# A change to a kernel

A Trainium2 kernel in raw Bass. Each change is traced through the code before it is run; then its result is given, and at the end why.

## The inputs

From the reference program:

~~~python
D_MODEL = 2048
BATCH = 1
SEQ = 256
DEPTH = 4
N_MIXERS = 4
N_SSD = (DEPTH + 3) // 4
N_FOX = (DEPTH + 2) // 4
N_MLA = (DEPTH + 1) // 4
N_S5 = DEPTH // 4
ALPHA = (2.0 * DEPTH) ** 0.25
BETA = (8.0 * DEPTH) ** -0.25
LN_EPS = 1e-5
RMS_EPS = 1e-6
Q_BLOCK = 128
SSD_EXPAND = 2
SSD_D_INNER = SSD_EXPAND * D_MODEL
SSD_HEADDIM = 64
SSD_HEADS = SSD_D_INNER // SSD_HEADDIM
SSD_GROUPS = 8
SSD_STATE = 128
SSD_CONV = 4
SSD_CHUNK = 128
SSD_CONV_DIM = SSD_D_INNER + 2 * SSD_GROUPS * SSD_STATE
SSD_IN_DIM = SSD_D_INNER + SSD_CONV_DIM + SSD_HEADS
DT_PROJ_SCALE = 0.1
FOX_HEADS = 16
FOX_HEAD_DIM = D_MODEL // FOX_HEADS
FOX_WIDTH = FOX_HEADS * FOX_HEAD_DIM
FOX_IN_DIM = 4 * FOX_WIDTH + FOX_HEADS
FGATE_PROJ_SCALE = 0.1
MLA_HEADS = 16
MLA_Q_RANK = 512
MLA_KV_RANK = 512
MLA_NOPE = 128
MLA_ROPE = 64
MLA_V = 128
MLA_WIDTH = MLA_HEADS * MLA_V
MLA_IN_DIM = MLA_Q_RANK + MLA_KV_RANK + MLA_ROPE + MLA_WIDTH
ROPE_BASE = 10000.0
S5_WIDTH = D_MODEL
S5_GROUP = 16
def setup_inputs(seed=0):
    out = dict(first_inputs(seed))
    for name, value in second_inputs(seed + 1).items():
        if name != "x":
            out[name + "_2"] = value
    return out
def setup_inputs(seed=0):
    import zlib
    import numpy as np
    out = dict(_drawn_inputs(seed))
    spreads = {}
    factors = {'ssd_conv_b': 5.59,
     'ssd_norm_w': 8.0,
     'mla_q_norm': 8.0,
     'mla_kv_norm': 8.0,
     's5_lambda_re': 64.0,
     's5_lambda_im': 64.0,
     's5_log_step': 64.0,
     's5_b_re': 64.0,
     's5_b_im': 64.0,
     's5_c_re': 64.0,
     's5_c_im': 64.0,
     's5_d': 6.666,
     's5_w_glu': 2.892,
     's5_b_glu': 8.0,
     'g_mix_2': 3.149,
     'diff_lambda_2': 4.531,
     'diff_subln_2': 5.566,
     'g_cross_2': 8.0,
     'g_mem_2': 8.0,
     'g_ffn_2': 4.094,
     'conv_b_2': 28.654,
     'g_final_2': 7.703}
    for name, (base, spread) in spreads.items():
        noise = np.random.default_rng([zlib.crc32(name.encode()), seed]).standard_normal(out[name].shape)
        drawn = base * np.exp(spread * noise) if base else spread * noise
        out[name] = jnp.asarray(drawn.astype(out[name].dtype))
    for name, factor in factors.items():
        out[name] = (out[name] * factor).astype(out[name].dtype)
    return out
~~~

## The kernel

This version passes the check below. Parts that the changes do not touch are left out, as marked.

~~~python
from contextlib import ExitStack
import numpy as np
import concourse.bass as bass
from concourse import mybir
F32 = mybir.dt.float32
F32R = mybir.dt.float32r
I32 = mybir.dt.int32
ACT = mybir.ActivationFunctionType
ALU = mybir.AluOpType
AX = mybir.AxisListType
P = 128
T = 256
TT = T // P
D = 2048
KC = D // P
# ... lines 16 to 19 left out
LEAD = 3
# ... lines 21 to 37 left out
def weight_stream(w):
    stream = np.zeros((SLOTS, P, SLOT), np.float32)
    at = [0]
# ... lines 41 to 50 left out
    def columns(m, *ranges, rows=D):
        for r in range(0, rows, 4 * P):
            put(*[(m, r, 4, c, n) for c, n in ranges])
    def rows(m, r, k):
        for c in range(0, D, N):
# ... lines 56 to 73 left out
    for b in range(5):
        for h in range(4 * b, min(4 * b + 4, FOX_HEADS)):
            columns(w["fox_w_in"], *[(i * D + h * P, P) for i in range(4)])
            if h == 0:
                narrow(w["fox_w_in"][:, 4 * D:])
# ... lines 79 to 119 left out
    for r in range(0, D, 4 * P):
# ... lines 121 to 153 left out
C_ID, C_TRI, C_TRIQ, C_ONES = 0, 128, 256, 384
# ... lines 155 to 159 left out
CONSTS = C_NHALF + 64
def shape_constants():
    c = np.zeros((P, CONSTS), np.float32)
    p = np.arange(P)
    c[:, C_ID:C_ID + P] = np.eye(P)
# ... lines 165 to 186 left out
def arrays(w):
# ... lines 188 to 191 left out
    con, hot, add = shape_constants()
    taps = np.concatenate([one["ssd_conv_w"], one["ssd_conv_b"][None]]).reshape(5, 48, P).transpose(2, 0, 1)
    ff = np.concatenate([one["conv_w_2"], one["conv_b_2"][None]]).reshape(4, 44, P).transpose(2, 0, 1)
    return {
        "stream": weight_stream(one),
        "x": one["x"],
        "con": con,
# ... lines 199 to 211 left out
        "s5_b": np.stack([one[k].reshape(64, P, 16).transpose(1, 0, 2).reshape(P, 1024)
                          for k in ("s5_b_re", "s5_b_im")], 1).reshape(P, D),
        "s5_c": np.stack([one[k].transpose(0, 2, 1).reshape(64, P, 16).transpose(1, 0, 2).reshape(P, 1024)
                          for k in ("s5_c_re", "s5_c_im")], 1).reshape(P, D),
# ... lines 216 to 224 left out
class At:
    def __init__(self, first, step=0, it=None):
        self.first, self.step, self.it = first, step, it
    def plus(self, k):
        return At(self.first + k, self.step, self.it)
    def over(self, k):
        assert self.step % k == 0
        return At(self.first // k, self.step // k, self.it)
    def times(self, k):
        return At(self.first * k, self.step * k, self.it)
    def value(self):
        return self.first if self.it is None else self.it * self.step + self.first
def wait(engine, sem, at, k=0):
    at = at.plus(k) if isinstance(at, At) else At(at + k)
    if at.it is not None:
        assert at.step + at.first > 0
        engine.wait_ge(sem, at.value())
    elif at.first > 0:
        engine.wait_ge(sem, at.first)
class Claims:
    def __init__(self):
        self.used, self.local, self.step, self.it = [0, 0], [0, 0], (0, 0), None
    def loop(self, it, step, start=1):
        self.it, self.step, self.local, self.start = it, step, [0, 0], start
# ... lines 249 to 252 left out
    def claim(self, pair):
        if self.it is None:
            self.used[pair] += 1
            return At(self.used[pair] - 1)
        self.local[pair] += 1
        return At(self.used[pair] - self.start * self.step[pair] + self.local[pair] - 1, self.step[pair], self.it)
# ... lines 259 to 261 left out
def program(nc, a, keep):
    def sb(name, shape, dt=F32, within=keep):
        return within.enter_context(nc.sbuf_tensor(name, shape, dt))
    def sem(name):
        return keep.enter_context(nc.semaphore(name))
    acc = sb("acc", [P, TT, D])
    XH = sb("XH", [P, KC, T], F32R)
    XL = sb("XL", [P, KC, T], F32R)
# ... lines 270 to 273 left out
    gain = sb("gain", [P, D])
    offs = sb("offs", [P, D])
    con = sb("con", [P, CONSTS])
# ... lines 277 to 292 left out
    ident = con[:, C_ID:C_ID + P]
    tri = con[:, C_TRI:C_TRI + P]
    triq = con[:, C_TRIQ:C_TRIQ + P]
    ones = con[:, C_ONES:C_ONES + P]
    mask = con[:, C_MASK:C_MASK + 384]
    iota = con[:, C_IOTA:C_IOTA + T]
    with ExitStack() as s:
        src = sb("src", [P, TT, D], within=s)
# ... lines 301 to 328 left out
    with ExitStack() as s:
# ... lines 330 to 369 left out
        with ExitStack() as s2:
            toep = sb("toep", [P, 16, 384], within=s2)
            with ExitStack() as s3:
                rows2 = sb("rows2", [P, D], within=s3)
# ... lines 374 to 379 left out
            cprob = toep_row[:, 0:D].rearrange("p (h q k) -> p h q k", h=MEM_HEADS, q=TT)
            cprobT = toep_row[:, D:2 * D].rearrange("p (h n) -> p h n", h=MEM_HEADS)
# ... lines 382 to 418 left out
    banks = keep.enter_context(nc.psum_tensor("banks", [P, 8, N], F32))
    bank = [banks[:, i, :] for i in range(8)]
    pairs = [(bank[0], bank[1]), (bank[2], bank[3])]
    COPIES = 32
    acs_dram = nc.dram_tensor("acs_scratch", [SSD_HEADS, T], F32, kind="Internal").ap()
    cum_dram = nc.dram_tensor("cum_scratch", [FOX_HEADS, T], F32, kind="Internal").ap()
    turns_dram = nc.dram_tensor("turns_scratch", [16, P, T], F32, kind="Internal").ap()
    rvec_dram = nc.dram_tensor("rvec_scratch", [COPIES, MIX_HEADS, N], F32, kind="Internal").ap()
    raw_loaded = [sem(f"raw_loaded{i}") for i in range(RING)]
    hi_ready = sem("hi_ready")
    lo_ready = sem("lo_ready")
    slots_used = sem("slots_used")
    free = [sem("pair0_free"), sem("pair1_free")]
    params_loaded = sem("params_loaded")
    ident_loaded = sem("ident_loaded")
    x_loaded = [sem(f"x_loaded{tt}") for tt in range(TT)]
    norm_loaded = sem("norm_loaded")
    src_ready = sem("src_ready")
    xt_done = sem("xt_done")
    xh_ready = sem("xh_ready")
    xl_ready = sem("xl_ready")
    half_done = sem("half_done")
    pow_asked = sem("pow_asked")
    pow_done = sem("pow_done")
    act_asked = sem("act_asked")
    act_done = sem("act_done")
    pe_asked = sem("pe_asked")
    kpeT_done = sem("kpeT_done")
    nat_ready = sem("nat_ready")
    head_nat = sem("head_nat")
    lat_done = sem("lat_done")
# ... lines 450 to 581 left out
    def split_high(act, n, early=False):
        if n.it is None and (n.first >= SLOTS or (n.first in EARLY and not early)):
            return
        wait(act, raw_loaded[n.first % RING], n.over(RING).times(16), 16)
        wait(act, slots_used, n, 1 - PARTS)
        at = slice(0, slot_width(n))
        nc.scalar.activation(WH[:, n.first % PARTS, at], raw[:, n.first % RING, at], ACT.Copy).then_inc(hi_ready, 1)
    def split_low(dve, n, early=False):
        if n.it is None and (n.first >= SLOTS or (n.first in EARLY and not early)):
            return
        wait(dve, hi_ready, n, 1)
        at = slice(0, slot_width(n))
        nc.vector.tensor_tensor(WL[:, n.first % RING, at], raw[:, n.first % RING, at],
                                WH[:, n.first % PARTS, at].bitcast(F32), ALU.subtract).then_inc(lo_ready, 1)
# ... lines 596 to 599 left out
    def low_in_halves(pool, n):
# ... lines 601 to 603 left out
        for lo in (0, half):
            at = slice(lo, lo + half)
# ... lines 606 to 608 left out
    def products(pe, n, chunks, width, pair, first, last, xh=XH, xl=XL, k0=0, cols=None, done=True, only=None,
                 tts=range(TT)):
        wait(pe, lo_ready, n, 1)
        place, low = n.first % PARTS, n.first % RING
        wh = WH[:, place, 0:chunks * width].rearrange("p (k n) -> p k n", k=chunks)
        wl = WL[:, low, 0:chunks * width].rearrange("p (k n) -> p k n", k=chunks)
        lo, hi = cols or (0, width)
        for k in only or range(chunks):
            for tt in tts:
                out = pairs[pair][tt][:, lo:hi]
                at = slice(tt * P, tt * P + P)
                start, stop = first and k == 0, last and k == chunks - 1
                nc.tensor.matmul(out, xh[:, k0 + k, at], wh[:, k, lo:hi], start=start, stop=False)
                nc.tensor.matmul(out, xh[:, k0 + k, at], wl[:, k, lo:hi], start=False, stop=False)
                ins = nc.tensor.matmul(out, xl[:, k0 + k, at], wh[:, k, lo:hi], start=False, stop=stop)
        if done:
            ins.then_inc(slots_used, 1)
        return ins
    def products_across(pe, n, pair, s, ks=range(4)):
# ... lines 628 to 631 left out
        for k in ks:
            for c in range(4):
                out = banks[:, 2 * pair + c // 2, (c % 2) * T:(c % 2) * T + T]
                at = slice(c * P, c * P + P)
# ... lines 636 to 641 left out
    def out_products_of(pe, claims, n, c, pair, chunks=4, first=0):
        wait(pe, free[pair], claims.claim(pair))
        products(pe, n.plus(c), chunks, N, pair, True, True, YH, YL, k0=first)
    def begin_half(pe, claims, slot, chunks, begun, c, upto):
        if begun[c] == 0 and c % 2 == 0:
            wait(pe, free[c // 2], claims.claim(c // 2))
        half_products(pe, At(slot + c), chunks, bank[c][:, :], 0, range(begun[c], upto))
        begun[c] = upto
    def last_products(pe, claims, slot, i, source, chunks=4, begun=(0, 0, 0, 0), turn_second=None, beside=None):
        for tt in range(TT):
            for c in range(4):
# ... lines 653 to 658 left out
                if c % 2 == 0 and (tt or not begun[c]):
                    wait(pe, free[c // 2], claims.claim(c // 2))
                rest = range(0 if tt else begun[c], chunks)
                half_products(pe, At(slot + c), chunks, bank[c][:, :], tt, rest).then_inc(slots_used if tt else half_done, 1)
                if tt == 1 and c == 2 and i is not None:
                    turn_groups(pe, i, source, 0, 2)
        if i is not None:
            turn_groups(pe, i, source, 2, 4)
    def half_products(pe, n, chunks, out, tt, ks):
# ... lines 668 to 671 left out
        at = slice(tt * P, tt * P + P)
# ... lines 673 to 677 left out
    def first_products(pe, claims, n, width, pair, i, source, ends=True):
        wait(pe, free[pair], claims.claim(pair))
        for s in range(2):
            pe.wait_ge(xl_ready, 8 * i + s + 1)
            products(pe, n.plus(s), 4, width, pair, s == 0, False, k0=4 * s, tts=(0,), done=False)
        turn_groups(pe, i, source, 4, 6)
        for s in range(2):
            pe.wait_ge(xl_ready, 8 * i + 4 + s + 1)
            products(pe, n.plus(s), 4, width, pair, s == 0, False, k0=4 * s, tts=(1,))
            turn_groups(pe, i, source, 6 + s, 7 + s)
        pe.wait_ge(xl_ready, 8 * i + 7)
        products(pe, n.plus(2), 4, width, pair, False, False, k0=8)
# ... lines 690 to 695 stand in the diff
            dve.wait_ge(half_done, half_count[0])
        else:
            dve.wait_ge(slots_used, slot + c + 1)
        at = acc[:, tt, c * N:c * N + N]
        ins = nc.vector.tensor_tensor(at, at, bank[c][:, :], ALU.add)
        if c % 2:
            ins.then_inc(free[c // 2], 1)
        dve.drain()
        nc.vector.bn_stats(stats[:, tt, c, :], at)
    half_count = [0]
    def add_out(dve, n, c, pair):
        wait(dve, slots_used, n, c + 1)
        for tt in range(TT):
            at = acc[:, tt, c * N:c * N + N]
            ins = nc.vector.tensor_tensor(at, at, pairs[pair][tt][:, :], ALU.add)
        ins.then_inc(free[pair], 1)
    def evacuate(act, dst, pair, n, width=N):
        wait(act, slots_used, n, 1)
        for tt in range(TT):
            ins = nc.scalar.activation(dst[:, tt, 0:width], pairs[pair][tt][:, 0:width], ACT.Copy)
        ins.then_inc(free[pair], 1)
# ... lines 717 to 723 left out
        place, low = n.first % PARTS, n.first % RING
        wh = WH[:, place, :].rearrange("p (k n) -> p k n", k=KC)
        wl = WL[:, low, :].rearrange("p (k n) -> p k n", k=KC)
        for k in range(KC):
            nc.tensor.matmul(out, wh[:, k, :], XH[:, k, :], start=k == 0, stop=False)
            nc.tensor.matmul(out, wl[:, k, :], XH[:, k, :], start=False, stop=False)
            ins = nc.tensor.matmul(out, wh[:, k, :], XL[:, k, :], start=False, stop=k == KC - 1)
        ins.then_inc(slots_used, 1)
    def keep_busy(pe, out, count):
        for _ in range(count):
            nc.tensor.transpose(out, ident, ident)
    def turn_groups(pe, i, source, lo, hi):
# ... lines 736 to 743 stand in the diff
            for k in range(4):
                ins = nc.tensor.transpose(bank[4 + q % 4][:, k * P:k * P + P],
                                          rows_of(source, tt, slice((c + k) * P, (c + k + 1) * P)), ident)
            ins.then_inc(xt_done, 1)
    def turn_high(act, i, lo=0, hi=8):
        for q in range(lo, hi):
            tt, c = q // 4, 4 * (q % 4)
            if i == 5:
                act.wait_ge(slots_used, CKV_SLOT + 2 * (q % 4) + 2)
            act.wait_ge(xt_done, 8 * i + q + 1)
            nc.scalar.activation(XH[:, c:c + 4, tt * P:tt * P + P],
                                 bank[4 + q % 4][:, :].rearrange("p (k t) -> p k t", k=4), ACT.Copy).then_inc(xh_ready, 1)
    def turn_low(dve, i, lo=0, hi=8):
        for q in range(lo, hi):
            tt, c = q // 4, 4 * (q % 4)
            dve.wait_ge(xh_ready, 8 * i + q + 1)
            at = (slice(None), slice(c, c + 4), slice(tt * P, tt * P + P))
            nc.vector.tensor_tensor(XL[at], bank[4 + q % 4][:, :].rearrange("p (k t) -> p k t", k=4),
                                    XH[at].bitcast(F32), ALU.subtract).then_inc(xl_ready, 1)
    def scale_residual(dve):
        for tt in range(TT):
            nc.vector.tensor_scalar(acc[:, tt, :], acc[:, tt, :], ALPHA, None, ALU.mult)
        dve.drain()
    turn_after = {0: 0, 1: 0, 2: 1, 3: 2, 4: 3, 5: 5, 6: 6, 7: 7}
    HALVES = [(tt, slice(h * D // 2, (h + 1) * D // 2)) for tt in range(TT) for h in range(2)]
    def statistics(dve, source, c):
        dve.drain()
        for tt in range(TT):
            nc.vector.bn_stats(stats[:, tt, c, :], source[:, tt, c * N:c * N + N])
    def last_out(dve, slot, i, norm, begun=False, low_second=None, beside=None):
# ... lines 774 to 784 left out
        if i is not None:
            turn_low(dve, i, 0, 2)
        add_half(dve, slot, 1, 3)
        norm(dve, 1)
        if i is not None:
            turn_low(dve, i, 2, 6)
            dve.wait_ge(lo_ready, slot + 3 + LEAD)
            split_low(dve, At(slot + 3 + LEAD))
            turn_low(dve, i, 6, 7)
            split_low(dve, At(slot + 4 + LEAD), True)
            turn_low(dve, i, 7, 8)
    def last_splits(act, slot, i, begun=False):
# ... lines 797 to 799 left out
        if i is not None:
            turn_high(act, i, 0, 2)
        split_high(act, At(slot + 2 + LEAD))
        if i is not None:
            turn_high(act, i, 2, 4)
        split_high(act, At(slot + 3 + LEAD))
        if i is not None:
            turn_high(act, i, 4, 6)
            split_high(act, At(slot + 4 + LEAD), True)
            turn_high(act, i, 6, 8)
    def aggregate(dve, tt, of=stats):
# ... lines 811 to 813 left out
    def layer_norm(r):
        def norm(dve, tt):
# ... lines 816 to 819 left out
            for at in halves:
                nc.vector.scalar_tensor_tensor(acc[:, tt, at], acc[:, tt, at], mv[:, tt, 0:1], gain[:, at],
# ... lines 822 to 824 left out
            for at in halves:
                nc.vector.scalar_tensor_tensor(acc[:, tt, at], acc[:, tt, at], powout[:, tt:tt + 1], offs[:, at],
# ... lines 827 to 830 left out
    def rms_norm(r, source, target):
        def norm(dve, tt, of=stats):
            aggregate(dve, tt, of)
            one = slice(tt, tt + 1)
# ... lines 835 to 845 left out
    def power(pool, count, lo=0, hi=TT):
        wait(pool, pow_asked, count)
        nc.gpsimd.tensor_tensor(powout[:, lo:hi], powin[:, lo:hi], con[:, C_NHALF:C_NHALF + hi - lo],
                                ALU.pow).then_inc(pow_done, 1)
    def norm_powers(pool, slot=None, r=None):
        for tt in range(TT):
# ... lines 852 to 867 left out
    def ssd_tensor(pe, claims):
        def turn_rows():
            pe.wait_ge(dt_rows, 1)
            for i, rows in enumerate((dtT, acsT, eaT)):
                for c in range(TT):
                    at = (i * TT + c) * 64
                    ins = nc.tensor.transpose(bank[6][:, at:at + 64], rows[:, c * P:c * P + P], ident[0:64, 0:64])
            ins.then_inc(dt_turned, 1)
        def turn_out(g):
            wait(pe, normed, g, 1)
            for k in range(4):
                for tt in range(TT):
                    ins = nc.tensor.transpose(bank[6 + k // 2][:, (k % 2) * T + tt * P:(k % 2) * T + tt * P + P],
                                              yn[:, tt, k * P:k * P + P], ident)
            ins.then_inc(yt_done, 1)
        def turn_half(g, tt):
            wait(pe, normed, g, 1 + tt)
            for k in range(4):
                ins = nc.tensor.transpose(bank[6 + k // 2][:, (k % 2) * T + tt * P:(k % 2) * T + tt * P + P],
                                          yn[:, tt, k * P:k * P + P], ident)
# ... lines 888 to 897 left out
        def group(g, n, first, last):
            wait(pe, free[1], claims.claim(1))
            for s in range(4):
                products(pe, n.plus(s), 4, N, 1, s == 0, s == 3, k0=4 * s)
# ... lines 902 to 905 left out
            wait(pe, free[0], claims.claim(0))
            products(pe, n.plus(4), 4, N, 0, True, False)
# ... lines 908 to 913 left out
            for k in range(6):
                for tt in range(TT):
                    source = natx[:, tt, k * P:k * P + P] if k < 4 else natbc[:, tt, (k - 4) * P:(k - 3) * P]
                    ins = nc.tensor.transpose(bank[4 + k // 2][:, (k % 2) * T + tt * P:(k % 2) * T + tt * P + P],
                                              source, ident)
            ins.then_inc(turned, 1)
            for s in range(1, 4):
                products(pe, n.plus(4 + s), 4, N, 0, False, s == 3, k0=4 * s)
            wait(pe, x_silu, g, 1)
            for tt in range(TT):
                for k in range(4):
                    nc.tensor.transpose(bank[4 + tt][:, k * P:k * P + P], xc[:, k, tt * P:tt * P + P], ident)
            nc.tensor.transpose(bank[6][:, 0:P], xc[:, 4, 0:P], ident).then_inc(back_done, 1)
# ... lines 927 to 931 left out
            if first:
                wait(pe, free[1], claims.claim(1))
            for c in range(3):
                if first:
                    products(pe, o.plus(c), 4, 256, 1, c == 0, False, k0=4 * c)
# ... lines 937 to 939 left out
            wait(pe, bnat_ready, g, 1)
            nc.tensor.matmul(bank[5][:, :], bnat[:, :], xdte[:, :], start=True, stop=True).then_inc(state_done, 1)
            if first:
                products(pe, o.plus(3), 4, 256, 1, False, True, k0=12)
            else:
                out_products_of(pe, claims, o, 3, 0)
            if last:
                turn_half(g, 0)
            diagonal(g, 1)
            wait(pe, y_read, g.times(3), 1)
            nc.tensor.matmul(bank[4][:, :], xc[:, 5, P:T], state[:, :], start=True, stop=True).then_inc(yoff_done, 1)
            if not first and not last:
# ... lines 952 to 958 stand in the diff
            group(At(i), At(1 + 16 * i), False, False)
        group(At(SSD_GROUPS - 1), At(1 + 16 * (SSD_GROUPS - 1)), False, True)
        pe.wait_ge(yl_ready, SSD_GROUPS)
        last_products(pe, claims, FOX_SLOT - 4, 1, acc, turn_second=lambda: turn_half(At(SSD_GROUPS - 1), 1))
    def ssd_scalar(act):
        def time_steps_one():
            act.wait_ge(dt_asked, 1)
            nc.scalar.activation(t2, t2, ACT.Exp, scale=-1.0)
            nc.scalar.activation(hcol[:, 1:2], hcol[:, 1:2], ACT.Exp)
            act.drain()
            nc.scalar.activation(t3, t2, ACT.Ln, bias=1.0).then_inc(dt_exp, 1)
        def time_steps_two():
# ... lines 971 to 1070 left out
    def ssd_vector(dve):
# ... lines 1072 to 1175 left out
        def group(g, n, first, last):
            if g.it is None:
                xs = slice(4 * g.first, 4 * g.first + 4)
                bc = slice(32 + g.first, 48, 8)
# ... lines 1180 to 1326 left out
        for tt in range(TT):
# ... lines 1328 to 1335 left out
    def pick(at):
        return slice(at.first, at.first + 1) if at.it is None else bass.ds(at.value(), 1)
    def turn_qk(pe, m, p, kind):
# ... lines 1339 to 1343 left out
        for j, at in enumerate((0, K_AT[kind])):
            for tt in range(TT):
                ins = nc.tensor.transpose(bank[4][:, j * T + tt * P:j * T + tt * P + P],
                                          nat[:, p, tt, at:at + P], ident)
        if kind == "mla":
            for tt in range(TT):
                ins = nc.tensor.transpose(bank[6][:, tt * P:tt * P + P], qpe[:, tt, :], ident)
        ins.then_inc(qkT_done, 1)
    def scores(pe, m, kind):
# ... lines 1353 to 1356 left out
        for c in range(2 if kind == "diff" else 1):
            rows = slice(64 * c, 64 * c + 64) if kind == "diff" else slice(0, P)
            for q, lo, keys in ((0, 0, P), (1, P, T)):
                at = slice(q * P, q * P + P)
# ... lines 1361 to 1365 left out
    def turn_probs(pe, m, kind):
# ... lines 1367 to 1371 left out
        for j in range(3):
            ins = nc.tensor.transpose(bank[6][:, j * P:j * P + P], prob[:, j * P:j * P + P], ident)
# ... lines 1374 to 1381 left out
    def turn_head(pe, m):
        wait(pe, head_ready, m, 1)
        for tt in range(TT):
            ins = nc.tensor.transpose(bank[7][:, T + tt * P:T + tt * P + P], yh[:, tt, :], ident)
        ins.then_inc(headT_done, 1)
    def head_to_sbuf(act, m, p, pair, n, kind):
        wait(act, slots_used, n, 1)
        wait(act, head_ready, m, -1)
        for tt in range(TT):
            ins = nc.scalar.activation(nat[:, p, tt, 0:WIDTH[kind]], pairs[pair][tt][:, 0:WIDTH[kind]], ACT.Copy)
        ins.then_inc(free[pair], 1)
# ... lines 1393 to 1470 left out
        for tt in range(TT):
# ... lines 1472 to 1489 left out
        for tt in range(TT):
# ... lines 1491 to 1497 left out
    def fox_tensor(pe, claims):
        def turn_gates():
            keep_busy(pe, bank[5][:, 0:P], 32)
            pe.wait_ge(gate_rows, 1)
            for tt in range(TT):
                nc.tensor.transpose(bank[7][:, T + tt * 16:T + tt * 16 + 16], cumT[:, tt * P:tt * P + P],
                                    ident[0:16, 0:16])
            for h in range(2):
                ins = nc.tensor.matmul(bank[6][:, h * T:h * T + T], ident[0:16, h:h + 1].to_broadcast([16, P]), cumT[:, :],
                                       start=True, stop=True)
            ins.then_inc(cum_done, 1)
        def body(m, n, first):
            o = 0
            for h in range(4):
                pair, p = h % 2, h % 2
                before, two = not (first and h == 0), not (first and h < 2)
                if first and h == 0:
                    first_products(pe, claims, n, N, pair, 1, acc)
                else:
                    wait(pe, free[pair], claims.claim(pair))
                for s in range(4):
                    if not (first and h == 0):
                        products(pe, n.plus(4 * h + s + o), 4, N, pair, s == 0, s == 3, k0=4 * s)
# ... lines 1521 to 1543 left out
        last_heads_tensor(pe, claims, FOX_HEADS - 1, "fox", MLA_SLOT - 4, 2, acc)
    def last_heads_tensor(pe, claims, m, kind, slot, i, source, chunks=4, begun=None):
# ... lines 1546 to 1681 left out
    def mla_tensor(pe, claims):
        first_products(pe, claims, At(MLA_SLOT), N, 0, 2, acc)
        wait(pe, free[1], claims.claim(1))
        for s in range(4):
            products(pe, At(MLA_SLOT + 4 + s), 4, N, 1, s == 0, s == 3, k0=4 * s)
        narrow_products(pe, At(MLA_SLOT + 8), bank[5][:, 0:T])
        z = MLA_SLOT + 9
        wait(pe, free[1], claims.claim(1))
        products(pe, At(z), 4, N, 1, True, False)
        pe.wait_ge(kpe_rows, 1)
        for tt in range(TT):
            ins = nc.tensor.transpose(bank[4][:, tt * 64:tt * 64 + 64], kpeT[0:64, tt * P:tt * P + P], ident[0:64, 0:64])
        ins.then_inc(kpe_turned, 1)
        products(pe, At(z + 1), 4, N, 1, False, False, k0=4, only=(0, 1), done=False)
        served_pe[0] += 1
        pe.wait_ge(pe_asked, served_pe[0])
        for j in range(2):
            for tt in range(TT):
                for k in range(4):
                    ins = nc.tensor.transpose(bank[4 + 2 * j + tt][:, k * P:k * P + P],
                                              lat[:, j, tt, k * P:k * P + P], ident)
                ins.then_inc(lat_done, 1)
        products(pe, At(z + 1), 4, N, 1, False, False, k0=4, only=(2, 3))
        products(pe, At(z + 2), 4, N, 1, False, False, k0=8)
        pe.wait_ge(latl_ready, 4)
        for tt in range(TT):
            ins = nc.tensor.transpose(bank[4][:, tt * P:tt * P + P], kper[:, tt, :], ident)
# ... lines 1709 to 1712 left out
        def up_queries(n, pair):
            wait(pe, free[pair], claims.claim(pair))
            products(pe, n, 4, 448, pair, True, True, LH, LL, cols=(0, 192), done=False)
        def up_keys(n, pair):
            products(pe, n, 4, 448, pair, True, True, LH, LL, k0=4, cols=(192, 448))
        def first_body(m):
            up(At(z + 3), m, 0)
            products(pe, At(z + 4), 4, N, 1, False, True, k0=12)
# ... lines 1721 to 1735 left out
        def body(m, n):
            o = n.plus(10)
            gate = [dict(k0=4 * s, only=part, done=part[-1] == 3) for s in range(3) for part in ((0, 1), (2, 3))]
# ... lines 1739 to 1741 left out
            wait(pe, free[1], claims.claim(1))
            products(pe, n.plus(1), 4, N, 1, True, False, **gate[0])
            turn_probs(pe, m.plus(-2), "mla")
            products(pe, n.plus(1), 4, N, 1, False, False, **gate[1])
            values(pe, m.plus(-2), 0, "mla")
            products(pe, n.plus(2), 4, N, 1, False, False, **gate[2])
            turn_qk(pe, m.plus(-1), 1, "mla")
            products(pe, n.plus(2), 4, N, 1, False, False, **gate[3])
            turn_head(pe, m.plus(-2))
            scores(pe, m.plus(-1), "mla")
            products(pe, n.plus(3), 4, N, 1, False, False, **gate[4])
            turn_probs(pe, m.plus(-1), "mla")
            products(pe, n.plus(3), 4, N, 1, False, False, **gate[5])
# ... lines 1755 to 1758 left out
            products(pe, n.plus(5), 4, N, 1, False, True, k0=12)
# ... lines 1760 to 1789 left out
        last_heads_tensor(pe, claims, MIX_HEAD - 1, "mla", S5_SLOT - 4, 3, acc, 4, begun)
# ... lines 1791 to 1882 left out
    def mla_vector(dve):
# ... lines 1884 to 1890 left out
        for tt in range(TT):
            nc.vector.tensor_scalar(ang[:, tt, :], con[:, C_FREQ:C_FREQ + 32], posf[:, tt:tt + 1], None, ALU.mult)
# ... lines 1893 to 1930 left out
        for j in range(2):
            for tt in range(TT):
                dve.wait_ge(lath_ready, 2 * j + tt + 1)
                at = (slice(None), slice(4 * j, 4 * j + 4), slice(tt * P, tt * P + P))
# ... lines 1935 to 2036 left out
    def s5_tensor(pe, claims):
        def across(i, ks=range(4)):
            pair, s = BLOCK5[i]
            if s == 0 and ks[0] == 0:
                wait(pe, free[pair], claims.claim(pair))
# ... lines 2042 to 2044 left out
        def turn_inputs(c):
# ... lines 2046 to 2048 left out
            for x in range(2):
                for j in range(4):
                    ins = nc.tensor.transpose(bank[4 + 2 * x][:, j * P:j * P + P],
                                              bs5[:, x, j, :, :].rearrange("p s i -> p (s i)"), ident)
# ... lines 2053 to 2083 left out
        pe.wait_ge(xl_ready, 25)
        keep_busy(pe, bank[4][:, 0:P], 60)
        turn_groups(pe, 3, acc, 4, 6)
        for i in range(4):
            pe.wait_ge(xl_ready, 28 + i + 1)
            across(i)
            if i < 2:
                turn_groups(pe, 3, acc, 6 + i, 7 + i)
# ... lines 2092 to 2112 left out
        def gate(j, i, pair):
            wait(pe, free[pair], claims.claim(pair))
# ... lines 2115 to 2123 left out
        for c in range(4):
            out_products_of(pe, claims, At(S5_SLOT + 56), c, c % 2)
            if c == 1:
                pe.wait_ge(rvec_ready, 1)
                turn_groups(pe, 4, memory, 0, 4)
        turn_groups(pe, 4, memory, 4, 8)
# ... lines 2130 to 2132 left out
    def s5_scalar(act):
# ... lines 2134 to 2159 left out
        def direct(c):
            act.wait_ge(direct_done, c + 1)
            view = bank[4][0:32, :].rearrange("p (j w) -> p j w", j=4)
            for q in range(4):
                at = slice(32 * q, 32 * q + 32)
# ... lines 2165 to 2179 left out
        def keep_z(b):
            act.wait_ge(slots_used, n + 16 + 4 * b + 4)
            pair = b % 2
            nc.scalar.activation(z5[:, 4 * b:4 * b + 4, :].rearrange("p c t -> p (c t)"),
                                 banks[:, 2 * pair:2 * pair + 2, :].rearrange("p b n -> p (b n)"),
                                 ACT.Copy).then_inc(free[pair], 1)
# ... lines 2186 to 2197 left out
        for c in range(CHUNKS5):
# ... lines 2199 to 2210 left out
            if c == 1:
                stack(0, (3, 4), range(16)).then_inc(free[0], 1)
            b = c // 2
            if 2 <= c < 8:
# ... lines 2215 to 2217 left out
                else:
                    stack(b, (0, 4), range(8, 16)).then_inc(free[b % 2], 1)
# ... lines 2220 to 2241 left out
        def glu(j, pair, last):
# ... lines 2243 to 2247 left out
            ins.then_inc(free[pair], 1)
# ... lines 2249 to 2271 left out
        turn_high(act, 4, 0, 4)
# ... lines 2273 to 2275 left out
        turn_high(act, 4, 4, 8)
        split_to(66)
    def s5_vector(dve):
# ... lines 2279 to 2284 left out
        def select(target, source, kind, powers, c):
            four = slice(4 * c, 4 * c + 4)
# ... lines 2287 to 2293 left out
            for x in range(2):
# ... lines 2295 to 2297 left out
                for h in range(2):
                    at = slice(64 * h, 64 * h + 64)
# ... lines 2300 to 2349 left out
        def lows(q):
            dve.wait_ge(y5h_ready, q + 1)
            at = (slice(None), slice(4 * q, 4 * q + 4), slice(None))
# ... lines 2353 to 2360 left out
        for q in range(4):
            at = slice(32 * q, 32 * q + 32)
            nc.vector.tensor_copy(jump5[at, 32 * (3 - q):32 * (3 - q) + 32], ident[at, 32 * q:32 * q + 32])
# ... lines 2364 to 2395 left out
        def add_outs(j, i, swap=0):
            for c in range(4):
# ... lines 2398 to 2401 left out
                elif c == 2:
                    turn_low(dve, 4, 0, 4)
# ... lines 2404 to 2424 left out
        for c in range(4):
            split_to(60 + c + LEAD)
            if c == 0:
                turn_low(dve, 4, 4, 8)
            add_out(dve, At(slot), c, c % 2)
            statistics(dve, acc, c)
# ... lines 2431 to 2524 left out
    def memory_tensor(pe, claims):
        for j in range(2):
            wait(pe, free[j], claims.claim(j))
        for s in range(4):
            pe.wait_ge(xl_ready, 36 + s + 1)
            for j in range(2):
                products(pe, At(CKV_SLOT + 2 * s + j), 4, N, j, s == 0, s == 3, k0=4 * s)
        wait(pe, free[1], claims.claim(1))
        pe.wait_ge(kv_nat, 1)
        for h in range(MEM_HEADS):
            for tt in range(TT):
                ins = nc.tensor.transpose(bank[2 + h // 2][:, (h % 2) * T + tt * P:(h % 2) * T + tt * P + P],
                                          knat[:, tt, h * P:h * P + P], ident)
        ins.then_inc(kT_done, 1)
        turn_groups(pe, 5, src, 0, 4)
    def memory_scalar(act):
# ... lines 2541 to 2553 left out
        ins.then_inc(free[1], 1)
        act.drain().then_inc(kT_ready, 1)
    def memory_vector(dve):
        residual, mixed = layer_norm(5), rms_norm(6, acc, src)
# ... lines 2558 to 2567 left out
        for tt in range(TT):
            split_low(dve, At(CKV_SLOT + 3 + 2 * tt + LEAD))
            for c in range(4):
                nc.vector.bn_stats(stats[:, tt, c, :], acc[:, tt, c * N:c * N + N])
# ... lines 2572 to 2579 left out
        for tt in range(TT):
# ... lines 2581 to 2624 left out
    def mix_tensor(pe, claims):
        def body(m, n, kind, before, first):
            for h in range(2):
                if first and h == 0:
                    first_products(pe, claims, n, 384, 0, 5, src)
                    continue
                wait(pe, free[h], claims.claim(h))
                one, two = not (first and h == 0), not first
                was = kind if h else before
                for s in range(4):
                    for part in ((0, 1), (2, 3)) if s == 0 else (range(4),):
                        products(pe, n.plus(4 * h + s), 4, 384, h, s == 0, s == 3, k0=4 * s, done=part[-1] == 3,
# ... lines 2637 to 2682 left out
    def mix_vector(dve):
# ... lines 2684 to 2716 left out
        last_heads_vector(dve, CROSS_HEAD - 1, "flat", CROSS_SLOT - 4, 6, rms_norm(7, acc, src), 2)
# ... lines 2718 to 2728 left out
    def cross_tensor(pe, claims):
        qT = nat[:, 1, :, :].rearrange("p t (h n) -> p (t h) n", n=T)
        def turn_query(tt):
            pe.wait_ge(cq_nat, tt + 1)
            for h in HEADS:
                ins = nc.tensor.transpose(column_bank(tt)[:, h * P:h * P + P], nat[:, 0, tt, h * P:h * P + P], ident)
# ... lines 2735 to 2742 left out
        def turn_weights(tt, b):
            pe.wait_ge(cprob_ready, 2 * tt + b + 1)
            for x in range(2):
                for kc in range(TT):
                    ins = nc.tensor.transpose(score_bank(tt, b)[:, x * T + kc * P:x * T + kc * P + P],
                                              cprob[:, 2 * b + x, tt, kc * P:kc * P + P], ident)
# ... lines 2749 to 2757 left out
        def turn_heads(tt):
            pe.wait_ge(co_nat, tt + 1)
            for h in HEADS:
                ins = nc.tensor.transpose(column_bank(tt)[:, h * P:h * P + P], nat[:, 0, tt, h * P:h * P + P], ident)
# ... lines 2762 to 2770 left out
        first_products(pe, claims, n, N, 0, 6, src, ends=False)
        products(pe, n.plus(3), 4, N, 0, False, True, k0=12, tts=(0,), done=False).then_inc(cq_half, 1)
        products(pe, n.plus(3), 4, N, 0, False, True, k0=12, tts=(1,), done=False, only=(0, 1))
        turn_query(0)
        products(pe, n.plus(3), 4, N, 0, False, True, k0=12, tts=(1,), only=(2, 3))
# ... lines 2776 to 2789 left out
    def cross_scalar(act):
# ... lines 2791 to 2796 left out
        nc.scalar.activation(nat[:, 0, 1, :], bank[1][:, :], ACT.Copy).then_inc(free[0], 1)
        act.drain().then_inc(cq_nat, 1)
        for tt in range(TT):
# ... lines 2800 to 2813 left out
    def cross_vector(dve):
# ... lines 2815 to 2838 left out
        def low_columns(tt):
            dve.wait_ge(coh_ready, tt + 1)
            at = slice(tt * P, tt * P + P)
# ... lines 2842 to 2868 left out
        last_out(dve, CROSS_SLOT + 4, 7, rms_norm(8, acc, src), True, beside=second_half)
    FF_BLOCKS = DFF // N
    def ffn_tensor(pe, claims):
        def turn_block(source, b):
            for k in range(4):
                for tt in range(TT):
                    ins = nc.tensor.transpose(bank[b + k // 2][:, (k % 2) * T + tt * P:(k % 2) * T + tt * P + P],
                                              source[:, tt, k * P:k * P + P], ident)
# ... lines 2877 to 2880 left out
        def turn_up_half(tt):
# ... lines 2882 to 2884 left out
            for k in range(4):
                ins = nc.tensor.transpose(bank[6 - tt][:, k * P:k * P + P], natu[:, tt, k * P:k * P + P], ident)
            ins.then_inc(uT2_done, 1)
        def body(i, n, first, last=False):
            if first:
                first_products(pe, claims, n, N, 0, 7, src)
            else:
                wait(pe, free[0], claims.claim(0))
                for s in range(4):
                    products(pe, n.plus(s), 4, N, 0, s == 0, s == 3, k0=4 * s)
# ... lines 2895 to 2901 left out
            else:
                wait(pe, free[1], claims.claim(1))
                products(pe, u, 4, N, 1, True, False)
# ... lines 2905 to 2907 left out
            if not first:
                for c in range(1, 4):
                    out_products_of(pe, claims, n.plus(4), c, 1 - c % 2)
                wait(pe, free[1], claims.claim(1))
                products(pe, u, 4, N, 1, True, False)
            for s in range(1, 3 if last else 4):
                products(pe, u.plus(s), 4, N, 1, False, s == 3, k0=4 * s)
            if last:
                products(pe, u.plus(3), 4, N, 1, False, True, k0=12, tts=(0,), done=False).then_inc(up_half, 1)
                products(pe, u.plus(3), 4, N, 1, False, True, k0=12, tts=(1,), only=(0, 1), done=False)
                turn_up_half(0)
                products(pe, u.plus(3), 4, N, 1, False, True, k0=12, tts=(1,), only=(2, 3))
# ... lines 2920 to 2930 left out
    def ffn_scalar(act):
# ... lines 2932 to 2934 left out
        def high_half(tt):
            act.wait_ge(hidden_ready, FF_BLOCKS + tt)
            at = slice(tt * P, tt * P + P)
            nc.scalar.activation(YH[:, :, at], hh[:, :, at], ACT.Copy).then_inc(fh_ready, 1)
        def body(i, n, first, last=False):
# ... lines 2940 to 2956 left out
            if last:
# ... lines 2958 to 2961 left out
                nc.scalar.activation(natu[:, 1, :], bank[3][:, :], ACT.Copy).then_inc(free[1], 1)
# ... lines 2963 to 2974 left out
        nc.scalar.activation(src[:, 1, D // 2:D], src[:, 1, D // 2:D], ACT.Copy, scale=powout[:, 1:2]).then_inc(scaled, 1)
    def ffn_vector(dve):
# ... lines 2977 to 2987 left out
        def hidden_half(tt):
            dve.wait_ge(uT2_done, FF_BLOCKS + tt)
            at = slice(tt * P, tt * P + P)
# ... lines 2991 to 2993 left out
        def low_half(tt):
            dve.wait_ge(fh_ready, FF_BLOCKS + tt)
            at = slice(tt * P, tt * P + P)
            nc.vector.tensor_tensor(YL[:, :, at], hh[:, :, at], YH[:, :, at].bitcast(F32), ALU.subtract).then_inc(fl_ready, 1)
        def times_gain(c):
            at = slice(c * N, c * N + N)
            return nc.vector.tensor_tensor(src[:, 1, at], acc[:, 1, at], gain[:, at], ALU.mult)
        def last_half():
# ... lines 3002 to 3013 left out
            nc.vector.tensor_scalar(src[:, 1, 0:D // 2], src[:, 1, 0:D // 2], powout[:, 1:2], None,
                                    ALU.mult).then_inc(src_ready, 1)
        def body(i, n, first):
            dve.drain()
            at = i.times(4)
            at = slice(at.first, at.first + 4) if at.it is None else bass.ds(at.value(), 4)
# ... lines 3020 to 3055 left out
            body(At(0, 1, it), At(FFN_SLOT - 4, 12, it), False)
        body(At(FF_BLOCKS - 1), At(SLOTS - 16), False)
        dve.drain()
        hidden_half(0)
        low_half(0)
        hidden_half(1)
        low_half(1)
        split_low(dve, At(SLOTS - 1))
        for c in range(4):
            add_half(dve, SLOTS - 4, 0, c)
        rms_norm(9, acc, src)(dve, 0)
        last_half()
# ... lines 3068 to 3075 stand in the diff
                wait(sp, slots_used, n, 1 - RING)
            source = a["stream"][n.first:n.first + 1] if n.it is None else a["stream"][bass.ds(n.value(), 1)]
            sp.dma_start(raw[:, n.first % RING, 0:width],
                         source[:, :, 0:width].rearrange("s p n -> (s p) n")).then_inc(raw_loaded[n.first % RING], 16)
        def load_each(first, after):
            for n in range(first, after):
                load(At(n))
        def load_run(first, period, count):
# ... lines 3084 to 3093 stand in the diff
        load_each(335, MIX_SLOT + 8)
        load_run(MIX_SLOT + 8, 12, MIX_HEADS // 2 - 1)
        load_each(CROSS_SLOT - 4, FFN_SLOT)
        load_run(FFN_SLOT, 12, 11)
        sp.wait_ge(src_ready, 34)
        sp.dma_start(a["y"][0:P, :], src[:, 0, :]).then_inc(out_stored, 16)
        sp.wait_ge(src_ready, 35)
        sp.dma_start(a["y"][P:T, 0:D // 2], src[:, 1, 0:D // 2]).then_inc(out_stored, 16)
        sp.wait_ge(scaled, 1)
        sp.dma_start(a["y"][P:T, D // 2:D], src[:, 1, D // 2:D]).then_inc(out_stored, 16)
# ... lines 3104 to 3111 stand in the diff
        pool.dma_start(cw[:, :, :], a["ssd_taps"]).then_inc(params_loaded, 16)
        pool.dma_start(nw[:, :], a["ssd_norm"]).then_inc(params_loaded, 16)
        pool.wait_ge(params_loaded, 80)
        ssd_pool(pool)
        pool.dma_start(fcol[:, :], a["fox_bias"]).then_inc(params_loaded, 16)
        norm_powers(pool, FOX_SLOT, 1)
        load_norm(pool, 2)
        pool.wait_ge(gate_rows, 1)
        pool.dma_start(cum_dram, cumT[:, :]).then_inc(cum_stored, 16)
        pool.wait_ge(cum_stored, 16)
        pool.wait_ge(cum_done, 1)
        pool.dma_start(cumk[:, 2:FOX_HEADS, :].rearrange("p h t -> p (h t)"),
# ... lines 3124 to 3139 left out
        norm_powers(pool, S5_SLOT, 3)
        s5_pool(pool)
        pool.wait_ge(bs_ready, 16)
        pool.wait_ge(csel_ready, 16)
        load_norm(pool, 4)
        memory_pool(pool)
        mix_pool(pool)
        norm_powers(pool, CROSS_SLOT, 7)
        load_norm(pool, 8)
        norm_powers(pool, FFN_SLOT, 8)
        load_norm(pool, 9)
        pool.dma_start(fw[:, :, :], a["ff_taps"]).then_inc(fw_loaded, 16)
# ... lines 3152 to 3163 stand in the diff
        s5_scalar(act)
        memory_scalar(act)
        turn_high(act, 5, 0, 6)
        split_high(act, At(MIX_SLOT + LEAD), True)
        turn_high(act, 5, 6, 8)
        mix_scalar(act)
        cross_scalar(act)
# ... lines 3171 to 3182 stand in the diff
        fox_vector(dve)
        dve.wait_ge(xt_done, 24)
        scale_residual(dve)
        mla_vector(dve)
        s5_vector(dve)
        memory_vector(dve)
        turn_low(dve, 5, 0, 6)
        split_low(dve, At(MIX_SLOT + LEAD), True)
        turn_low(dve, 5, 6, 8)
        mix_vector(dve)
        cross_vector(dve)
        ffn_vector(dve)
# ... lines 3195 to 3201 stand in the diff
        s5_tensor(pe, claims)
        memory_tensor(pe, claims)
        mix_tensor(pe, claims)
        cross_tensor(pe, claims)
        ffn_tensor(pe, claims)
def kernel(**inputs):
    import concourse.bacc as bacc
    from concourse.bass_utils import run_bass_kernel_spmd
    nc = bacc.Bacc("TRN2", target_bir_lowering=False, num_devices=1, dynamic_dma_scratch_size=4096)
    data = arrays(inputs)
    ins = {f"in_{k}": np.ascontiguousarray(v) for k, v in data.items()}
    a = {k: nc.dram_tensor(f"in_{k}", v.shape, mybir.dt.from_np(v.dtype), kind="ExternalInput").ap()
         for k, v in data.items()}
    a["y"] = nc.dram_tensor("out_y", (T, D), F32, kind="ExternalOutput").ap()
    build(nc, a)
    result = run_bass_kernel_spmd(nc, [ins], core_ids=[0])
    return result.results[0]["out_y"].reshape(1, T, D)
~~~

## The check

Each version is built for the chip and then run in the instruction-level simulator with its race detector on. The run must end, and the outputs must be finite and agree with the reference within bounds. A version can fail by a data race, a semaphore race, a deadlock, NaN or inf, wrong values, a read of memory that it has not written, or a refusal by the build. The simulator fills memory that was never written with NaN and refuses most reads of bytes that still belong to an earlier tile.

## Change 1, to the kernel above

~~~diff
--- before.py
+++ after.py
@@ -690,6 +690,23 @@
         pe.wait_ge(xl_ready, 8 * i + 8)
         if ends:
             products(pe, n.plus(3), 4, width, pair, False, True, k0=12)
+    def opening(pe, claims):
+        pe.wait_ge(ident_loaded, 16)
+        keep_busy(pe, bank[4][:, 0:P], 16)
+        turn_groups(pe, 0, acc, 0, 2)
+        wait(pe, free[0], claims.claim(0))
+        for s in range(2):
+            pe.wait_ge(xl_ready, s + 1)
+            products(pe, At(s), 4, 256, 0, s == 0, False, k0=4 * s, tts=(0,), done=False)
+            turn_groups(pe, 0, acc, 2 + s, 3 + s)
+        turn_groups(pe, 0, acc, 4, 6)
+        for s in range(2):
+            pe.wait_ge(xl_ready, 4 + s + 1)
+            products(pe, At(s), 4, 256, 0, s == 0, False, k0=4 * s, tts=(1,))
+            turn_groups(pe, 0, acc, 6 + s, 7 + s)
+        for s in range(2, 4):
+            pe.wait_ge(xl_ready, 4 + s + 1)
+            products(pe, At(s), 4, 256, 0, False, s == 3, k0=4 * s)
     def add_half(dve, slot, tt, c):
         if tt == 0:
             half_count[0] += 1
@@ -736,8 +753,7 @@
         for q in range(lo, hi):
             tt, c = q // 4, 4 * (q % 4)
             if i == 0:
-                pe.wait_ge(x_loaded[tt], 16)
-                pe.wait_ge(ident_loaded, 16)
+                pe.wait_ge(x_loaded[tt], 16 * (c // 8 + 1))
             else:
                 pe.wait_ge(src_ready, 4 * turn_after[i] + 2 * tt + c // 8 + 1)
             wait(pe, xl_ready, 8 * i + q - 3)
@@ -952,7 +968,7 @@
                 wait(pe, free[0], claims.claim(0))
                 for s in range(4):
                     products(pe, n.plus(12 + s), 4, 256, 0, s == 0, s == 3, k0=4 * s)
-        first_products(pe, claims, At(0), 256, 0, 0, acc)
+        opening(pe, claims)
         narrow_products(pe, At(4), bank[7][:, 0:T])
         group(At(0), At(5), True, False)
         for i in range(1, SSD_GROUPS - 1):
@@ -3068,8 +3084,9 @@
     block = keep.enter_context(nc.Block())
     @block.sync
     def _(sp):
-        def load_x(tt):
-            sp.dma_start(acc[:, tt, :], a["x"][tt * P:tt * P + P, :]).then_inc(x_loaded[tt], 16)
+        def load_x(tt, h):
+            at = slice(h * D // 2, (h + 1) * D // 2)
+            sp.dma_start(acc[:, tt, at], a["x"][tt * P:tt * P + P, at]).then_inc(x_loaded[tt], 16)
         def load(n):
             width = slot_width(n)
             if n.it is not None or n.first >= RING:
@@ -3084,10 +3101,15 @@
             with sp.Fori(0, count) as it:
                 for s in range(period):
                     load(At(first + s, period, it))
-        load_x(0)
-        load_each(0, 2)
-        load_x(1)
-        load_each(2, 17)
+        sp.dma_start(ident, a["con"][:, C_ID:C_ID + P]).then_inc(ident_loaded, 16)
+        load(At(0))
+        load_x(0, 0)
+        load(At(1))
+        load_x(0, 1)
+        load_x(1, 0)
+        load(At(2))
+        load_x(1, 1)
+        load_each(3, 17)
         load_run(17, 48, (SSD_GROUPS - 2) // 3)
         load_each(113, 119)
         load_run(119, 12, 18)
@@ -3104,8 +3126,7 @@
         sp.wait_ge(out_stored, 48)
     @block.gpsimd
     def _(pool):
-        pool.dma_start(ident, a["con"][:, C_ID:C_ID + P]).then_inc(ident_loaded, 16)
-        pool.wait_ge(x_loaded[1], 16)
+        pool.wait_ge(x_loaded[1], 32)
         pool.dma_start(con[:, C_TRI:CONSTS], a["con"][:, C_TRI:CONSTS]).then_inc(params_loaded, 16)
         pool.dma_start(hrow[:, :], a["ssd_rows"].rearrange("o h -> (o h)").partition_broadcast(P)).then_inc(params_loaded, 16)
         pool.dma_start(hcol[:, :], a["ssd_cols"]).then_inc(params_loaded, 16)
@@ -3152,12 +3173,13 @@
         norm_powers(pool)
     @block.scalar
     def _(act):
-        turn_high(act, 0, 0, 4)
-        for n in range(LEAD):
-            split_high(act, At(n))
-        turn_high(act, 0, 4, 6)
-        split_high(act, At(LEAD))
+        split_high(act, At(0))
+        turn_high(act, 0, 0, 2)
+        split_high(act, At(1))
+        turn_high(act, 0, 2, 6)
+        split_high(act, At(2))
         turn_high(act, 0, 6, 8)
+        split_high(act, At(3))
         ssd_scalar(act)
         fox_scalar(act)
         mla_scalar(act)
@@ -3171,12 +3193,13 @@
         ffn_scalar(act)
     @block.vector
     def _(dve):
-        turn_low(dve, 0, 0, 4)
-        for n in range(LEAD):
-            split_low(dve, At(n))
-        turn_low(dve, 0, 4, 6)
-        split_low(dve, At(LEAD))
+        split_low(dve, At(0))
+        turn_low(dve, 0, 0, 2)
+        split_low(dve, At(1))
+        turn_low(dve, 0, 2, 6)
+        split_low(dve, At(2))
         turn_low(dve, 0, 6, 8)
+        split_low(dve, At(3))
         ssd_vector(dve)
         dve.wait_ge(xt_done, 16)
         scale_residual(dve)
@@ -3195,7 +3218,6 @@
     @block.tensor
     def _(pe):
         claims = Claims()
-        turn_groups(pe, 0, acc, 0, 4)
         ssd_tensor(pe, claims)
         fox_tensor(pe, claims)
         mla_tensor(pe, claims)
~~~

### Trace

1. Hunks in the diff's order.
 - `opening(pe, claims)` is new: 16 warm-up transposes into `bank[4]`, `turn_groups` for q 0 to 7 (banks 4 to 7), and products of slots 0 to 3 into pair 0 (banks 0 and 1). It touches `ident_loaded`, `x_loaded`, `free[0]`, `xl_ready`, `lo_ready`, `slots_used`, `xt_done`.
 - `turn_groups`: for i == 0 the wait becomes `x_loaded[tt] >= 16 * (c // 8 + 1)`, and the `ident_loaded` wait goes.
 - `ssd_tensor` calls `opening` in place of `first_products(..., At(0), 256, 0, 0, acc)`.
 - SP: `load_x(tt, h)` loads half a row block; each half adds 16 to `x_loaded[tt]`. `ident` is loaded by SP, and slots 0 to 2 are interleaved.
 - Pool: the `ident` load is removed; the wait becomes `x_loaded[1] >= 32`.
 - ACT and DVE: splits 0 to 3 and turns 0 to 7 are reordered.
 - PE: the leading `turn_groups(pe, 0, acc, 0, 4)` is removed.

2. Identity. The writer is `sp.dma_start(ident, a["con"][:, C_ID:C_ID + P]).then_inc(ident_loaded, 16)`, one DMA on its own semaphore. PE's first instruction is `pe.wait_ge(ident_loaded, 16)`, ahead of `keep_busy` and every turn. Does any earlier PE read exist? The old leading `turn_groups` is removed, and `ssd_tensor` reaches `opening` before its groups. The Pool constant load covers only `con[:, C_TRI:CONSTS]`, columns from 128, so it does not overlap `ident`. `params_loaded` still counts five DMAs before `pool.wait_ge(params_loaded, 80)`: con, hrow, hcol, cw, nw. Closed.

3. Warm-up operands. `keep_busy(pe, bank[4][:, 0:P], 16)` transposes an fp32 128x128 into 512 bytes of one bank, which is legal. Bank 4 is then rewritten by q = 0 on the same engine, and ACT reads it only after `xt_done` reaches 1. By the skill's TensorE page matmuls complete in program order, so no warm-up write is still running then. Closed.

4. Coverage of q on PE. The calls give (0,2), (2,3), (3,4), (4,6), (6,7), (7,8): eight groups, each with one `xt_done` increment. The old total was also 8, so `8 * i + q + 1` stays right for i = 1 and `dve.wait_ge(xt_done, 16)` keeps its meaning.

5. Does the new order deadlock?
 - ACT does split 0, turns 0 and 1, split 1, turns 2 to 5, split 2, turns 6 and 7, split 3. DVE follows the same order.
 - PE q = 0, 1 needs x only. Its `xl_ready` waits are -3 and -2, so empty.
 - s = 0 needs `xl_ready` 1 and `lo_ready` 1; DVE does split 0 and then turn 0. PE then turns q = 2.
 - s = 1 needs `xl_ready` 2 and `lo_ready` 2. DVE's split 1 follows turns 0 and 1, and ACT's split 1 comes before turn 2. PE then turns q = 3, 4, 5; q = 4 needs `xl_ready` 1 and q = 5 needs 2.
 - Second half, s = 0: `xl_ready` 5, met within turns 2 to 5. Then q = 6 needs 3. s = 1 needs 6, met by turn 5; q = 7 needs 4.
 - s = 2 needs `xl_ready` 7 and `lo_ready` 3; split 2 comes before turn 6. s = 3 needs 8 and 4; split 3 is last.
 - `split_high` of slot 3 waits `slots_used >= 4 - PARTS`. PARTS is in lines left out. By then ACT has passed turn 7, whose transposes follow both second-half products, so `slots_used` reaches 2 without it. The old code split slots 0 to 2 with no product finished, so slot 2's wait must be empty there, giving PARTS at least 3; slot 3 needs at most 1. No cycle.

6. Accumulation. For tt = 0, `start` is true at s = 0, k = 0 in bank 0; for tt = 1 it is true at s = 0, k = 0 in bank 1. These are different banks, so neither clears the other's bits. Slots 2 and 3 pass `first=False`, and `stop` comes at s = 3, k = 3. Slots 0 and 1 signal only on the tts=(1,) call, and slots 2 and 3 on their default, so `slots_used` gains 4 in order. `free[0]` is claimed once, as before. Closed.

7. Bank reuse. q = 4 rewrites bank 4 after `xl_ready >= 1`. DVE's low for q = 0 reads bank 4 after `xh_ready` 1, so both the ACT read and the DVE read are done. q = 5 to 7 follow the same pattern with 2 to 4. Products write banks 0 and 1, away from the turns. Closed.

8. The x loads. The SP order is ident, slot 0, `load_x(0, 0)`, slot 1, `load_x(0, 1)`, `load_x(1, 0)`, slot 2, `load_x(1, 1)`. `load` waits only when `n.first >= RING`. The old code loaded slots 0 to 16 up front by the same rule; here slots 1 and 2 have no product finished before x arrives, and a wait on `slots_used` there would not be a wait on x in any case. So nothing on SP waits for `load_x(0, 0)` to finish before `load_x(0, 1)` is issued.
 Both halves do `.then_inc(x_loaded[0], 16)`. PE's q = 0 has c = 0, so it waits `x_loaded[0] >= 16` and reads `acc[:, 0, 0:128]` and on, written by the first half only. Can the 16 come from both DMAs?

9. The skill's DMA page says each participating engine posts its own +1, that completion is not FIFO per issuing engine, and that two DMAs in flight on one semaphore let a wait for the first one's count pass early on the second one's increments. Each half has 128 partitions, so k = 16. With, say, 12 increments from columns 0:1024 and 4 from columns 1024:2048, the wait for 16 passes while four engines' share of the first half is not in. PE would then transpose bytes still being written. The intervening slot load orders nothing, since SP does not wait on it.

10. Same test for tt = 1: q = 4 and q = 5 wait `x_loaded[1] >= 16`, while `load_x(1, 0)` and `load_x(1, 1)` are both in flight. The same ambiguity holds. Waits for 32 (q = 2, 3, 6, 7 and Pool's `pool.wait_ge(x_loaded[1], 32)`) are met only by the full sum of both halves, so they close.

11. Does another wait cover q = 0? PE's only earlier wait is `ident_loaded`, and that DMA is issued before the x load. Nothing closes it. The old code had one DMA per `x_loaded[tt]`, with the single count 16.

12. Weighing. The rearranged engine order, counts, banks and accumulation groups hold. The fault is the intermediate wait `16 * (c // 8 + 1)` at value 16 on a semaphore shared by two unordered DMAs. It is a property of the program on every schedule, met at PE's first turn; the data hazard on `acc` follows from it. The forecast is a semaphore race reported on `x_loaded[0]`. The remaining doubt is whether the detector treats two DMAs of one queue as ordered.

Verdict before the run: it fails with a semaphore race (chance of passing: 17 in 100).

### Result

The version failed with a semaphore race.

~~~text
SemaphoreRace: PE (I-9066) waits for semaphore $113 x_loaded0 >= 16, which can be met by SP (I-54) (incremented it to 16) and also by SP (I-56) (incremented it to 32): on hardware the wait may pass after either.
~~~

## Trying a fix

Steps 8 to 12 found this. PE's wait for `x_loaded0 >= 16` (I-9066) can be met by increments of SP's I-54 or I-56, the two `load_x` halves. Each half needs its own semaphore; `x_loaded[1]` has the same slip. Serial loads would give up the overlap.

~~~diff
--- before.py
+++ after.py
@@ -432,5 +432,5 @@
     params_loaded = sem("params_loaded")
     ident_loaded = sem("ident_loaded")
-    x_loaded = [sem(f"x_loaded{tt}") for tt in range(TT)]
+    x_loaded = [[sem(f"x_loaded{tt}_{h}") for h in range(2)] for tt in range(TT)]
     norm_loaded = sem("norm_loaded")
     src_ready = sem("src_ready")
@@ -754,5 +754,5 @@
             tt, c = q // 4, 4 * (q % 4)
             if i == 0:
-                pe.wait_ge(x_loaded[tt], 16 * (c // 8 + 1))
+                pe.wait_ge(x_loaded[tt][c // 8], 16)
             else:
                 pe.wait_ge(src_ready, 4 * turn_after[i] + 2 * tt + c // 8 + 1)
@@ -3087,5 +3087,5 @@
         def load_x(tt, h):
             at = slice(h * D // 2, (h + 1) * D // 2)
-            sp.dma_start(acc[:, tt, at], a["x"][tt * P:tt * P + P, at]).then_inc(x_loaded[tt], 16)
+            sp.dma_start(acc[:, tt, at], a["x"][tt * P:tt * P + P, at]).then_inc(x_loaded[tt][h], 16)
         def load(n):
             width = slot_width(n)
@@ -3127,5 +3127,6 @@
     @block.gpsimd
     def _(pool):
-        pool.wait_ge(x_loaded[1], 32)
+        for h in range(2):
+            pool.wait_ge(x_loaded[1][h], 16)
         pool.dma_start(con[:, C_TRI:CONSTS], a["con"][:, C_TRI:CONSTS]).then_inc(params_loaded, 16)
         pool.dma_start(hrow[:, :], a["ssd_rows"].rearrange("o h -> (o h)").partition_broadcast(P)).then_inc(params_loaded, 16)
~~~

Every `x_loaded` semaphore now counts one DMA, so 16 means that exactly that half has landed. PE waits for a half before its first transpose from it, and Pool waits for both halves of the second block. Two semaphores are added, and the total is in lines left out; a left-out use of `x_loaded` would also break the build. Both risks look small. A second fault in the reordered opening stays possible, though its counts and banks trace clean. Chance of passing: 88 in 100.

The patched version passed the check.

The run confirms that one semaphore per half closes the race on both `x_loaded` rows, and that the two added semaphores and left-out lines do not break the build; the patched version was not run on a chip. The patch cures the fault and gives up nothing of the change. Pool's two waits keep the meaning of the old wait for 32. No hunk was tested alone.

## Why change 1 failed

The rule that decides is in the Trainium skill's DMA page: a DMA's 16 is up to sixteen separate +1s, and with two DMAs in flight on one semaphore the second's early engines can fill the first's count. Before the change each `x_loaded[tt]` had one DMA, so 16 meant all of it. On a chip the output could be wrong: PE could transpose stale parts of `acc`, and the page reports such stale reads on trn2.

The trace in hindsight. Step 9 decided it, with step 8 supplying the two increments and step 11 ruling out a covering wait. Step 8 has two false asides. One is that the old code loaded slots 0 to 16 "up front": `load_run` repeats with a period of 12 and `load` writes `raw[:, n.first % RING, 0:width]`, so RING must divide 12, and slots from RING on wait for `slots_used`. Slots 1 and 2 still issue without a wait, since the old order had to split slot 2 before any product had signalled. The other is "a wait on `slots_used` there would not be a wait on x in any case". In `opening` the first `slots_used` increment follows `pe.wait_ge(xl_ready, 4 + s + 1)` with s = 0, hence the turns that read x; such a wait would depend on x. The finding needs neither. Step 5's wait for slot 3 rests partly on PARTS, which is left out; the patched version's pass bears out that there is no deadlock. The failing run settles the doubt in step 12: the detector does not take these two DMAs of one queue as ordered. Step 10's second instance on `x_loaded[1]` is gone in the patched version.

To carry over. When one DMA is split so that a consumer can start after the first part, check that each part that is waited for alone has its own semaphore, or that the next part is issued only after the earlier one has landed or after the consumer's wait has passed; a wait for 16 on a semaphore shared with a second DMA in flight does not show that the first has landed.
